# Two-layer trunk with three attention branches, layer norms and gated feed-forward

A Trainium2 kernel in Tile, and a series of changes to it. Each change is traced through the code, then its result is given.

The kernel streams weight blocks through `raw` tiles, splits them into `whi` and `wlo` float32r parts, and multiplies them on the TensorEngine into `mm` banks of PSUM. Between those matmuls a scheduler, `Tasks`, steps Python generators that emit the smaller work: transposes, gates, the attention branches `t_apair`, `t_cpair` and `t_bscore`, and the mixing of their outputs. The generators share three `aux` banks, which with the five `mm` banks make up the eight that the Trainium skill's page on PSUM gives each partition, and four SBUF slots of tag `work`. `active()` limits by weight which of the heavy generators are stepped together, `tick` spends a budget of credit on them, and `force` steps them until a flag is set. The flags order the emitted code, while Tile orders the instructions and hands out the slots of each tag in order of first write.

## The inputs

The reference program's inputs, by name, type and shape:

~~~text
x: float32 [1, 256, 2048]
w_in: float32 [2, 2048, 6920]
gate_bias: float32 [2, 8]
conv_w: float32 [2, 4, 1536]
lam: float32 [2, 4, 64]
subln_a: float32 [2, 128]
norm_c: float32 [2, 192]
rel_bias: float32 [2, 6, 513]
w_out: float32 [2, 2048, 2048]
ln1_g: float32 [2, 2048]
ln1_b: float32 [2, 2048]
w_gate: float32 [2, 2048, 5632]
w_up: float32 [2, 2048, 5632]
w_down: float32 [2, 5632, 2048]
ln2_g: float32 [2, 2048]
ln2_b: float32 [2, 2048]
~~~

## The kernel

This version passes the check below. Parts that the changes do not touch are left out, as marked.

~~~python
import math
import numpy as np
import concourse.bacc as bacc
import concourse.bass as bass
import concourse.tile as tile
from concourse import mybir
from concourse.bass_utils import run_bass_kernel_spmd
F32 = mybir.dt.float32
F32R = mybir.dt.float32r
BF16 = mybir.dt.bfloat16
AF = mybir.ActivationFunctionType
ALU = mybir.AluOpType
AX = mybir.AxisListType
P = 128
SEQ = 256
NT = SEQ // P
D = 2048
DEPTH = 2
KD = D // P
A_HEADS, A_W = 4, 512
B_HEADS, B_W = 6, 768
C_HEADS, C_W, C_HD = 4, 768, 192
VW = C_HD + 1
CONV_K = 4
OFF_B = 3 * A_W
OFF_C = OFF_B + 3 * B_W
OFF_G = OFF_C + 4 * C_W
D_FF = 5632
FF_SPLIT = (6, 5)
KH = FF_SPLIT[0] * 4
REL = 513
CHUNK = 64
ALPHA = (2.0 * DEPTH) ** 0.25
SLOPES = tuple(2.0 ** (-8.0 * (h + 1) / A_HEADS) for h in range(A_HEADS))
NEG = -1e30
H_BUFS = 6
RAW_BUFS = 3
AHEAD = 2
SKEW = 4
PIECES = ((0, 2), (2, 4), (4, 8), (8, 12), (12, 16))
FAR_AHEAD = 4
EVAC_ACT = (0, 1)
LAST_SKEW = 6
DVE_TR = ((("cqk", 2), 0), (("cqk", 2), 1), (("aqk", 1), 0), (("aqk", 0), 1), (("aqk", 1), 1))
G_PAD = 32
WARM = 9
MM_BUFS = 5
AUX_BUFS = 3
MAX_UNITS = 4
BUDGET = 0.65
IN_BUDGET = (0.75,) * 7
def host_constants():
    p = np.arange(P)
    ident = np.eye(P, dtype=np.float32)
    tri = (p[:, None] <= p[None, :]).astype(np.float32)
    ones = np.ones((P, P), np.float32)
    cmask = np.where(p[:, None] <= p[None, :], 0.0, NEG).astype(np.float32)
    k = np.arange(SEQ)
    q = P + p
    dist = np.abs(q[:, None] - k[None, :]).astype(np.float32)
    allowed = (k[None, :] // CHUNK) <= (q[:, None] // CHUNK)
    ab = np.stack([np.where(allowed, -np.float32(s) * dist, np.float32(NEG)) for s in SLOPES], 1)
    return np.ascontiguousarray(np.concatenate(
        [ident, tri, ones, cmask, ab.reshape(P, -1)], 1).astype(np.float32))
CONST_W = 4 * P + A_HEADS * SEQ
class Tasks:
    def __init__(self):
        self.q = []
        self.credit = 0.0
    def add(self, gen, unit=0):
        self.q.append([gen, 0, unit])
    def _run(self, e):
        r = next(e[0], None)
        if r is None:
            self.q.remove(e)
            return 0.0
        e[1] = r[0]
        return r[1]
    def active(self):
        n, out = 0, []
        for e in self.q:
            n += e[2]
            if e[2] == 0 or n <= MAX_UNITS:
                out.append(e)
        return out
    def tick(self, budget):
        self.credit = min(self.credit + budget, budget)
        act = self.active()
        for e in act:
            e[1] -= 1
        for e in act:
            if self.credit <= 0:
                break
            if e[1] <= 0:
                self.credit -= self._run(e)
    def force(self, cond):
        while not cond():
            assert self.q, "nothing left that could satisfy the condition"
            for e in self.active():
                if cond():
                    return
                self._run(e)
    def drain(self):
        while self.q:
            for e in self.active():
                self._run(e)
def bcast(ap, n, offset, pattern):
    return bass.AP(tensor=ap.tensor, offset=ap.offset + offset, ap=[[0, n]] + pattern)
class Trunk:
    def __init__(self, tc, ctx, x, w_in, gate_bias, conv_w, lam, subln_a, norm_c, rel_bias, w_out,
                 ln1_g, ln1_b, w_gate, w_up, w_down, ln2_g, ln2_b, cst, out):
        self.tc, self.nc, self.ctx = tc, tc.nc, ctx
        self.__dict__.update(x=x, w_in=w_in, gate_bias=gate_bias, conv_w=conv_w, lam=lam, subln_a=subln_a,
                             norm_c=norm_c, rel_bias=rel_bias, w_out=w_out, ln1_g=ln1_g, ln1_b=ln1_b,
                             w_gate=w_gate, w_up=w_up, w_down=w_down, ln2_g=ln2_g, ln2_b=ln2_b, cst=cst, out=out)
        self.tasks = Tasks()
        pool = lambda name, bufs=1, **kw: ctx.enter_context(tc.tile_pool(name=name, bufs=bufs, **kw))
        self.const = pool("const")
        self.res = pool("res")
        self.xtp = pool("xtp")
        self.wp = pool("wp")
        self.small = pool("small", bufs=4)
        self.psum = pool("psum", space=bass.MemoryType.PSUM)
        self.flags = set()
        self.cms = {}
    def setup(self):
        nc = self.nc
        c = self.const.tile([P, CONST_W], F32, name="cst_sb")
# ... lines 129 to 132 left out
        self.ones = c[:, 2 * P:3 * P]
        self.cmask = c[:, 3 * P:4 * P]
        o = 4 * P
        self.abias = c[:, o:o + A_HEADS * SEQ].rearrange("p (h k) -> p h k", h=A_HEADS)
        self.xs = [self.res.tile([P, D], F32, name=f"x{t}") for t in range(NT)]
        self.load_x(nc.sync, 0, 0)
        warm = self.const.tile([P, 512], BF16, name="warm")
        nc.vector.memset(warm, 0.0)
        wps = self.aux()
        for i in range(WARM):
            nc.tensor.matmul(wps, warm[:, 0:P], warm, start=True, stop=True)
        self.mhalf = self.const.tile([P, 4], F32, name="mhalf")
        nc.vector.memset(self.mhalf, -0.5)
    def load_x(self, eng, t, c):
        s = slice(c * 512, (c + 1) * 512)
        eng.dma_start(out=self.xs[t][:, s], in_=self.x[0, t * P:(t + 1) * P, s])
    def late_setup(self):
# ... lines 150 to 152 left out
        raw = self.const.tile([n, P], F32, name="convraw")
        nc.sync.dma_start(out=raw, in_=self.conv_w.rearrange("l k (c p) -> (l k c) p", p=P))
        self.convT = self.const.tile([P, n], F32, name="convT")
        def task():
            yield 6, 0.0
            ps = self.aux()
            nc.tensor.transpose(out=ps[:, 0:n], in_=raw, identity=self.ident[0:n, 0:n])
            yield 1, 0.1
            nc.vector.tensor_copy(self.convT, ps[:, 0:n])
            self.flags.add("conv")
        self.tasks.add(task())
    def aux(self):
        return self.psum.tile([P, 512], F32, name="aux", tag="aux", bufs=AUX_BUFS)
    def load_pair(self, p):
# ... lines 167 to 169 left out
        raw = self.wp.tile([P, 2, 1024], F32, name="raw", tag="raw", bufs=RAW_BUFS)
# ... lines 171 to 179 left out
    def convert(self, j):
# ... lines 181 to 184 left out
        hi = self.wp.tile([P, 1024], F32R, name="whi", tag="whi", bufs=H_BUFS)
        lo = self.wp.tile([P, 1024], F32R, name="wlo", tag="wlo", bufs=H_BUFS)
# ... lines 187 to 195 left out
    def run_groups(self, groups):
# ... lines 197 to 210 left out
        for g in groups:
# ... lines 212 to 218 left out
            for (k, t, bs) in order:
# ... lines 220 to 228 left out
                for b in bs:
                    if (t, b) not in banks:
                        banks[t, b] = self.psum.tile([P, 512], F32, name="mm", tag="mm", bufs=MM_BUFS)
# ... lines 232 to 244 left out
    def split(self, ps, hi, lo):
        self.nc.scalar.copy(out=hi, in_=ps)
        self.nc.vector.tensor_tensor(out=lo, in0=ps, in1=hi.bitcast(F32), op=ALU.subtract)
    def new_xt(self):
        return [self.xtp.tile([P, 4, SEQ], F32R, name=n, tag=n, bufs=4) for n in ("xth", "xtl")]
    def tr_block(self, srcs, dst, slot0, t):
        ps = self.aux()
        for i, s in enumerate(srcs):
            self.nc.tensor.transpose(out=ps[:, i * P:(i + 1) * P], in_=s, identity=self.ident)
        n = len(srcs)
        v = ps[:, 0:n * P].rearrange("p (k q) -> p k q", q=P)
        hi = dst[0][:, slot0:slot0 + n, t * P:(t + 1) * P]
        lo = dst[1][:, slot0:slot0 + n, t * P:(t + 1) * P]
        self.split(v, hi, lo)
    def ln_load(self, g, b, l):
        nc = self.nc
        lg = self.lnpool.tile([P, D], F32, name="lng", tag="lng")
        lb = self.lnpool.tile([P, D], F32, name="lnb", tag="lnb")
        nc.sync.dma_start(out=lg, in_=bcast(g, P, l * D, [[1, D]]))
        nc.sync.dma_start(out=lb, in_=bcast(b, P, l * D, [[1, D]]))
        self.ln = (lg, lb)
    def res_evac(self, t, c, bank, first, stats):
        nc = self.nc
        z = self.xs[t][:, c * 512:(c + 1) * 512]
        if first:
            nc.vector.scalar_tensor_tensor(out=z, in0=z, scalar=ALPHA, in1=bank, op0=ALU.mult, op1=ALU.add)
        else:
            nc.vector.tensor_tensor(out=z, in0=z, in1=bank, op=ALU.add)
        if stats is not None:
            nc.vector.bn_stats(out=stats[t][:, c, :], in_=z)
    def ln_stats(self):
        return [self.small.tile([P, 4, 6], F32, name="bst", tag="bst", bufs=4) for _ in range(NT)]
    def ln_finish(self, t, stats):
        nc = self.nc
        mv = self.small.tile([P, 2], F32, name="mv")
        nc.vector.bn_aggr(out=mv, in_=stats[t].rearrange("p c s -> p (c s)"))
        ve = self.small.tile([P, 1], F32, name="ve")
        nc.gpsimd.tensor_scalar(out=ve, in0=mv[:, 1:2], scalar1=1.0, scalar2=1e-5, op0=ALU.mult, op1=ALU.add)
        rs = self.small.tile([P, 1], F32, name="rs")
        nc.gpsimd.tensor_tensor(out=rs, in0=ve, in1=self.mhalf[:, 0:1], op=ALU.pow)
        return mv, rs
    def ln_apply(self, t, k0, k1, mv, rs):
        nc = self.nc
        s = slice(k0 * P, k1 * P)
        z = self.xs[t][:, s]
        lg, lb = self.ln
        nc.vector.scalar_tensor_tensor(out=z, in0=z, scalar=mv[:, 0:1], in1=lg[:, s], op0=ALU.subtract, op1=ALU.mult)
        nc.vector.scalar_tensor_tensor(out=z, in0=z, scalar=rs, in1=lb[:, s], op0=ALU.mult, op1=ALU.add)
# ... lines 293 to 296 left out
        def apply(t, i):
            if (t, i) not in applied:
                applied.add((t, i))
                if mvrs is not None:
                    self.ln_apply(t, *PIECES[i], *mvrs[t])
# ... lines 302 to 312 left out
        def lhs(k, t):
            need(t, piece(k))
            hi, lo = xt[k // 4]
            s = slice(t * P, (t + 1) * P)
            return hi[:, k % 4, s], lo[:, k % 4, s]
# ... lines 318 to 330 left out
    def attn_consts(self, l):
        nc, ap = self.nc, self.apool
        self.gb = ap.tile([P, 8], F32, name="gb")
        nc.sync.dma_start(out=self.gb, in_=bcast(self.gate_bias, P, l * 8, [[1, 8]]))
        self.nrm = ap.tile([P, C_HD], F32, name="nrm")
        nc.sync.dma_start(out=self.nrm, in_=bcast(self.norm_c, P, l * C_HD, [[1, C_HD]]))
        self.sub = ap.tile([P, P], F32, name="sub")
        nc.sync.dma_start(out=self.sub, in_=bcast(self.subln_a, P, l * P, [[1, P]]))
    def work(self, shape):
        return self.bpool.tile(shape, F32, name="work", tag="work", bufs=4)
    def stg_tile(self):
        return self.apool.tile([P, 512], F32, name="stg", tag="stg", bufs=3)
    def qk_tile(self, tag, bufs):
        return self.apool.tile([P, 4, SEQ + 3], F32, name="qk", tag=tag, bufs=bufs)
    def dve_tr(self, out, in_, n):
        for i in range(4):
            for j in range(4):
                self.nc.vector.transpose(out=out[32 * j:32 * j + 32, 0:n, 32 * i:32 * i + 32],
                                         in_=in_[32 * i:32 * i + 32, 0:n, 32 * j:32 * j + 32])
            yield 1, 0.05 + 0.3 * n
# ... lines 351 to 364 left out
    def evac_copy(self, t, out, in_):
        (self.nc.scalar.copy if t in EVAC_ACT else self.nc.vector.tensor_copy)(out=out, in_=in_)
    def evac_qk(self, t, bank, dst, scaled, scale, flag):
        nc = self.nc
        stg = self.stg_tile()
        n = scaled * P
        if n:
            nc.scalar.mul(out=stg[:, 0:n], in_=bank[:, 0:n], mul=scale)
        if n < 512:
            (nc.scalar.copy if t in EVAC_ACT else nc.vector.tensor_copy)(out=stg[:, n:], in_=bank[:, n:])
        self.tasks.add(self.t_qk(stg, dst, t, flag))
    def wait_flags(self, *fl):
        while not all(f in self.flags for f in fl):
            yield 1, 0.0
    def t_conv(self, l, blk):
        nc = self.nc
        yield from self.wait_flags("conv", (("cqk", blk), 0), (("cqk", blk), 1))
        yield 1, 0.0
        raw = self.cqk[blk]
        for i in range(4):
            c = blk * 4 + i
            w = [self.convT[:, (l * CONV_K + k) * 12 + c:(l * CONV_K + k) * 12 + c + 1] for k in range(CONV_K)]
            acc = self.apool.tile([P, SEQ], F32, name="cacc", tag="cacc", bufs=2)
# ... lines 388 to 394 left out
            yield 1, 0.5
            nc.scalar.activation(out=raw[:, i, 3:], in_=acc, func=AF.Silu)
        self.flags.add(("conv", blk))
    def t_gates(self, l):
# ... lines 399 to 402 left out
        sm = lambda n: ap.tile([P, NT, 4], F32, name=n)
# ... lines 404 to 406 left out
        yield 1, 0.3
        nc.scalar.activation(out=e, in_=na, func=AF.Exp)
        yield 1, 0.0
        nc.vector.tensor_scalar(out=u, in0=e, scalar1=1.0, scalar2=None, op0=ALU.add)
# ... lines 411 to 414 left out
        yield 1, 0.8
        nc.scalar.activation(out=lu, in_=u, func=AF.Ln)
        yield 1, 0.0
        nc.vector.tensor_tensor(out=lu, in0=lu, in1=d, op=ALU.add)
        nc.vector.tensor_tensor(out=lf, in0=mn, in1=lu, op=ALU.subtract)
        yield 2, 0.6
        ps = self.aux()
        nc.tensor.matmul(ps[:, 0:4], self.tri, lf[:, 0], start=True, stop=True)
        nc.tensor.matmul(ps[:, 4:8], self.ones, lf[:, 0], start=True, stop=False)
        nc.tensor.matmul(ps[:, 4:8], self.tri, lf[:, 1], start=False, stop=True)
        b, a = sm("g_b"), sm("g_a")
        nc.vector.tensor_copy(b, ps[:, 0:8].rearrange("p (t h) -> p t h", t=NT))
# ... lines 427 to 429 left out
        for t in range(NT):
            nc.tensor.transpose(out=ps[0:4, t * P:(t + 1) * P], in_=a[:, t], identity=self.ident)
        full = [ap.tile([P, SEQ], F32, name="gm", tag="cacc", bufs=2) for i in range(2)]
        nc.gpsimd.memset(full[0], 0.0)
# ... lines 434 to 444 left out
        M = m[0]
        ps = self.aux()
        for t in range(NT):
            nc.tensor.transpose(out=ps[:, t * 4:t * 4 + 4], in_=M[:, t * P:(t + 1) * P], identity=self.ident[0:4, 0:4])
        mt, em = sm("g_mt"), sm("g_em")
        nc.vector.tensor_tensor(out=mt, in0=ps[:, 0:8].rearrange("p (t h) -> p t h", t=NT), in1=b, op=ALU.add)
        nc.scalar.activation(out=em, in_=mt, func=AF.Exp, scale=-1.0)
        self.ca, self.cM, self.cem = a, full[0], em
        self.flags.add("gates")
        yield 1, 0.3
    def t_cpair(self, h0):
        nc, ap = self.nc, self.apool
        yield from self.wait_flags("gates", "cv", ("sig", 0), ("sig", 1))
        a = self.ca
        ps = self.aux()
        for i in range(2):
            nc.tensor.matmul(ps[:, i * SEQ:(i + 1) * SEQ], self.ident[:, h0 + i:h0 + i + 1].to_broadcast([P, P]),
                             self.cM, start=True, stop=True)
        yield 1, 0.0
        ws = []
        for i in range(2):
            ws.append(self.work([P, 3 * P]))
            for j in range(2):
                o = i * SEQ + j * P
                nc.vector.scalar_tensor_tensor(out=ws[i][:, 2 * j * P:(2 * j + 1) * P], in0=ps[:, o:o + P], scalar=-1.0, in1=self.cmask,
                                               op0=ALU.mult, op1=ALU.add)
        yield 1, 1.2
        for i in range(2):
            w, h = ws[i], h0 + i
            nc.scalar.activation(out=w[:, P:2 * P], in_=ps[:, i * SEQ + P:(i + 1) * SEQ], func=AF.Exp,
                                 bias=a[:, 0, h:h + 1], scale=-1.0)
            nc.scalar.activation(out=w[:, 0:P], in_=w[:, 0:P], func=AF.Exp, bias=a[:, 0, h:h + 1])
            nc.scalar.activation(out=w[:, 2 * P:], in_=w[:, 2 * P:], func=AF.Exp, bias=a[:, 1, h:h + 1])
        yield 1, 0.1
        c = h0 * C_HD // P
        whole, half = ((c, 0, P), (c + 2, 0, P)), ((c + 1, 0, 64), (c + 1, 64, P))
        sc = [self.aux() for _ in range(2)]
        def score(i, piece, sb, first):
            j, p0, p1 = piece
            o, q0 = sb * SEQ, sb * P
            kt = self.cqk[(6 + j) // 4][p0:p1, (6 + j) % 4, 3 + sb * P:3 + (sb + 1) * P]
            qt = self.cqk[j // 4][p0:p1, j % 4, 3 + q0:3 + SEQ]
            nc.tensor.matmul(sc[i][:, o:o + SEQ - q0], kt, qt, start=first and sb == 0, stop=not first and sb == 1)
        for i in range(2):
            for sb in range(2):
                score(i, whole[i], sb, True)
        for sb in range(2):
            for i in range(2):
                score(i, half[i], sb, False)
        yield 1, 0.1
        for i in range(2):
            nc.vector.scalar_tensor_tensor(out=ws[i], in0=sc[i][:, 0:3 * P], scalar=C_HD ** -0.5, in1=ws[i],
                                           op0=ALU.mult, op1=ALU.mult)
        yield 3, 1.1
        v = self.cv
        av = []
        for i in range(2):
            ps, w, h = self.aux(), ws[i], h0 + i
            nc.tensor.matmul(ps[:, 0:VW], w[:, 0:P], v[:, 0, h], start=True, stop=True)
            nc.tensor.matmul(ps[:, SEQ:SEQ + VW], w[:, P:2 * P], v[:, 0, h], start=True, stop=False)
            nc.tensor.matmul(ps[:, SEQ:SEQ + VW], w[:, 2 * P:], v[:, 1, h], start=False, stop=True)
            av.append(ps.rearrange("p (t d) -> p t d", t=NT))
        yield 1, 0.0
        dm = self.small.tile([P, 2, NT], F32, name="dm")
        ss = self.small.tile([P, 2 * NT], F32, name="ss")
        for i in range(2):
            nc.vector.tensor_copy(dm[:, i], av[i][:, :, C_HD])
        nc.vector.scalar_tensor_tensor(out=dm, in0=dm, scalar=-1.0, in1=dm, op0=ALU.mult, op1=ALU.max)
        nc.vector.tensor_tensor(out=dm, in0=dm, in1=self.cem[:, :, h0:h0 + 2].rearrange("p t h -> p h t"), op=ALU.max)
        nc.vector.reciprocal(out=dm, in_=dm)
        yield 1, 0.8
        junk = ws[0]
        for i in range(2):
            for t in range(NT):
                nc.scalar.activation(out=junk[:, 0:C_HD], in_=av[i][:, t, 0:C_HD], func=AF.Square,
                                     scale=dm[:, i, t:t + 1], accum_out=ss[:, i * NT + t:i * NT + t + 1])
        rr = self.rms(ss, C_HD, dm.rearrange("p i t -> p (i t)"))
        yield 2, 0.0
        for i in range(2):
            for t in range(NT):
                y = self.mixc[t][:, (h0 + i) * C_HD:(h0 + i + 1) * C_HD]
# ... lines 526 to 529 left out
    def rms(self, ss, n, r):
        nc = self.nc
        k = ss.shape[-1]
        ve = self.small.tile([P, 4], F32, name="rve")
        nc.gpsimd.tensor_scalar(out=ve[:, 0:k], in0=ss, scalar1=1.0 / n, scalar2=1e-6, op0=ALU.mult, op1=ALU.add)
        rs = self.small.tile([P, 4], F32, name="rrs")
        nc.gpsimd.tensor_tensor(out=rs[:, 0:k], in0=ve[:, 0:k], in1=self.mhalf[:, 0:k], op=ALU.pow)
        nc.gpsimd.tensor_tensor(out=rs[:, 0:k], in0=rs[:, 0:k], in1=r, op=ALU.mult)
        return rs
# ... lines 539 to 550 left out
    def evac_o(self, t, bank, c0, w, o=0):
        self.evac_copy(t, self.mixc[t][:, c0:c0 + w], bank[:, o:o + w])
    def t_og(self, t):
        yield from self.wait_flags(*[("conv", i) for i in range(3)])
        self.nc.scalar.activation(out=self.mixc[t], in_=self.mixc[t], func=AF.Sigmoid)
        self.flags.add(("sig", t))
        yield 1, 0.7
        for h in range(C_HEADS):
            y = self.mixc[t][:, h * C_HD:(h + 1) * C_HD]
            self.nc.gpsimd.tensor_tensor(out=y, in0=y, in1=self.nrm, op=ALU.mult)
        yield 1, 0.0
    def t_bscore(self, h0, t):
        nc, ap = self.nc, self.bpool
        nb = t + 1
        nk = nb * P
        need = [(("bqk", b), u) for b in sorted({h0 // 4, (6 + h0) // 4, (7 + h0) // 4}) for u in range(NT)]
        yield from self.wait_flags(*need, "bmask")
        yield 1, 0.0
        ps = self.aux()
        for i in range(2):
            h = h0 + i
            q = self.bqk[h // 4][:, h % 4, 3 + t * P:3 + (t + 1) * P]
            k = self.bqk[(6 + h) // 4][:, (6 + h) % 4, 3:3 + nk]
            nc.tensor.matmul(ps[:, i * SEQ:i * SEQ + nk], q, k, start=True, stop=True)
        yield 1, 0.0
        e = self.work([P, 2, SEQ])
        mx = self.small.tile([P, 2], F32, name="mx")
        z = self.small.tile([P, 2], F32, name="z")
        for i in range(2):
            bias = self.brev[:, h0 + i, nk - 1::-1] if nk < SEQ else self.brev[:, h0 + i, ::-1]
            nc.vector.tensor_tensor_reduce(out=e[:, i, 0:nk], in0=ps[:, i * SEQ:i * SEQ + nk], in1=bias, scale=1.0,
                                           scalar=-3.0e38, op0=ALU.add, op1=ALU.max, accum_out=mx[:, i:i + 1])
        nc.vector.tensor_scalar(out=mx, in0=mx, scalar1=-1.0, scalar2=None, op0=ALU.mult)
        yield 1, 0.2 + 0.4 * nb
        for i in range(2):
            nc.scalar.activation(out=e[:, i, 0:nk], in_=e[:, i, 0:nk], func=AF.Exp, bias=mx[:, i:i + 1],
                                 accum_out=z[:, i:i + 1])
        yield 1, 0.0
        nc.vector.reciprocal(out=z, in_=z)
        for i in range(2):
            nc.vector.tensor_scalar(out=e[:, i, 0:nk], in0=e[:, i, 0:nk], scalar1=z[:, i:i + 1], scalar2=None,
                                    op0=ALU.mult)
        yield 1, 0.5 + 0.15 * nb
        ps = self.aux()
        for i in range(2):
            for b in range(nb):
                nc.tensor.transpose(out=ps[:, (i * nb + b) * P:(i * nb + b + 1) * P], in_=e[:, i, b * P:(b + 1) * P],
                                    identity=self.ident)
        yield 1, 0.0
        if h0 not in self.beT:
            self.beT[h0] = ap.tile([P, 2, SEQ + P], F32, name="beT", tag="beT", bufs=3)
        self.evac_copy(h0 // 2 % 2, self.beT[h0][:, :, t * P:t * P + nk],
                       ps[:, 0:2 * nk].rearrange("p (i k) -> p i k", i=2))
        self.flags.add(("be", h0, t))
        yield 1, 0.5
    def t_bout(self, h0, last_in):
        nc = self.nc
        j = 10 + h0
        b = j // 4
        yield from self.wait_flags(("be", h0, 0), ("be", h0, 1), *[("mix", i, u) for i in range(b) for u in range(NT)])
        while last_in.get("progress", 0) < min(4 * b + 5, KD):
            yield 1, 0.0
        eT = self.beT[h0]
        ps = self.aux()
        for i in range(2):
            v, d0 = (self.bva, h0 + i) if h0 < 4 else (self.bvb, h0 + i - 4)
            d = slice(d0 * P, (d0 + 1) * P)
            o = i * SEQ
            nc.tensor.matmul(ps[:, o:o + P], v[:, 0, d], eT[:, i, 0:P], start=True, stop=True)
            nc.tensor.matmul(ps[:, o + P:o + SEQ], v[:, 0, d], eT[:, i, P:SEQ], start=True, stop=False)
            nc.tensor.matmul(ps[:, o + P:o + SEQ], v[:, 1, d], eT[:, i, SEQ:], start=False, stop=True)
        yield 1, 0.0
        hi, lo = self.mix_block(b)
        k = slice(j % 4, j % 4 + 2)
        self.split(ps.rearrange("p (i q) -> p i q", i=2), hi[:, k], lo[:, k])
        for u in range(NT):
            self.flags.add(("B", h0, u))
        yield 1, 0.6
    def t_aprep(self, l):
# ... lines 630 to 632 left out
        pr = ap.tile([P, 4, 64], F32, name="lamt", tag="cacc", bufs=2)
# ... lines 634 to 637 left out
        s = ap.tile([P, 2], F32, name="lsum")
        nc.vector.tensor_reduce(out=s, in_=pr[:, 0:2], axis=AX.X, op=ALU.add)
        nc.scalar.activation(out=s, in_=s, func=AF.Exp)
        self.nlam = ap.tile([P, 1], F32, name="nlam")
        nc.vector.tensor_scalar(out=self.nlam, in0=s[:, 1:2], scalar1=s[:, 0:1], scalar2=-lam_init,
# ... lines 643 to 645 left out
        nc.gpsimd.memset(self.brev[0:CHUNK, :, 0:CHUNK], NEG)
        self.flags.add("bmask")
        self.flags.add("lam")
        yield 1, 0.3
    def t_apair(self, h0, t):
        nc = self.nc
        nb = t + 1
        nk = nb * P
        yield from self.wait_flags(*[(("aqk", b), u) for b in range(2) for u in range(NT)], "lam", ("av", t))
        yield 1 + 4 * t, 0.0
        sc = [self.aux() for _ in range(2)]
        for i in range(2):
            for m in range(2):
                s = slice(m * 64, (m + 1) * 64)
                nc.tensor.matmul(sc[m][:, i * SEQ:i * SEQ + nk], self.aqk[0][s, h0 + i, 3 + t * P:3 + (t + 1) * P],
                                 self.aqk[1][s, h0 + i, 3:3 + nk], start=True, stop=True)
        yield 1, 0.0
        es = [self.work([P, 2, SEQ]) for _ in range(2)]
        mx = self.small.tile([P, 2, 2], F32, name="mx")
        z = self.small.tile([P, 2, 2], F32, name="z")
        rz = self.small.tile([P, 2, 2], F32, name="rz")
        cc = self.small.tile([P, 2], F32, name="cc")
        for i in range(2):
            for m in range(2):
                nc.vector.tensor_tensor_reduce(out=es[i][:, m, 0:nk], in0=sc[m][:, i * SEQ:i * SEQ + nk],
                                               in1=self.abias[:, h0 + i, SEQ - nk:], scale=1.0, scalar=-3.0e38,
                                               op0=ALU.add, op1=ALU.max, accum_out=mx[:, i, m:m + 1])
        nc.vector.tensor_scalar(out=mx, in0=mx, scalar1=-1.0, scalar2=None, op0=ALU.mult)
        del sc
        yield 1, 0.4 + 0.8 * nb
        for i in range(2):
            for m in range(2):
                nc.scalar.activation(out=es[i][:, m, 0:nk], in_=es[i][:, m, 0:nk], func=AF.Exp, bias=mx[:, i, m:m + 1],
                                     accum_out=z[:, i, m:m + 1])
        yield 2, 0.0
        nc.vector.reciprocal(out=rz, in_=z)
        for i in range(2):
            nc.vector.scalar_tensor_tensor(out=cc[:, i:i + 1], in0=z[:, i, 0:1], scalar=self.nlam, in1=rz[:, i, 1:2],
                                           op0=ALU.mult, op1=ALU.mult)
        for i in range(2):
            nc.vector.scalar_tensor_tensor(out=es[i][:, 0, 0:nk], in0=es[i][:, 1, 0:nk], scalar=cc[:, i:i + 1],
                                           in1=es[i][:, 0, 0:nk], op0=ALU.mult, op1=ALU.add)
        yield 2, 0.9 + 0.3 * nb
        ps = self.aux()
        for i in range(2):
            for b in range(nb):
                nc.tensor.transpose(out=ps[:, i * nk + b * P:i * nk + (b + 1) * P],
                                    in_=es[i][:, 0, b * P:(b + 1) * P], identity=self.ident)
        for i in range(2):
            nc.scalar.copy(out=es[i][:, 1, 0:nk], in_=ps[:, i * nk:(i + 1) * nk])
        yield 1, 0.0
        ps = self.aux()
        for i in range(2):
            for b in range(nb):
                nc.tensor.matmul(ps[:, i * P:(i + 1) * P], es[i][:, 1, b * P:(b + 1) * P],
                                 self.av[:, b, (h0 + i) * P:(h0 + i + 1) * P], start=(b == 0), stop=(b == nb - 1))
        yield 1, 0.0
        ss = self.small.tile([P, 2], F32, name="ssa")
        for i in range(2):
            nc.scalar.activation(out=es[i][:, 0, 0:P], in_=ps[:, i * P:(i + 1) * P], func=AF.Square, scale=rz[:, i, 0:1],
                                 accum_out=ss[:, i:i + 1])
        del es
        rr = self.rms(ss, P, rz[:, :, 0])
        yield 2, 0.0
        for i in range(2):
            nc.vector.scalar_tensor_tensor(out=self.mixa[t][:, (h0 + i) * P:(h0 + i + 1) * P],
                                           in0=ps[:, i * P:(i + 1) * P], scalar=rr[:, i:i + 1],
                                           in1=self.sub, op0=ALU.mult, op1=ALU.mult)
            self.flags.add(("A", h0 + i, t))
        yield 1, 0.7
    def mix_block(self, b):
        if self.mixt[b] is None:
            self.mixt[b] = self.new_xt()
        return self.mixt[b]
    def mix_ready(self, k, t):
        return (("mix", k // 4, t) if k < 10 else ("B", (k - 10) // 2 * 2, t)) in self.flags
    def t_mix(self, b, t, last_in):
        src, need = [], []
        for j in range(4 * b, min(4 * b + 4, 10)):
            if j < 6:
                src.append(self.mixc[t][:, j * P:(j + 1) * P])
                need += [("C", j * P // C_HD), ("C", (j * P + P - 1) // C_HD)]
            else:
                src.append(self.mixa[t][:, (j - 6) * P:(j - 5) * P])
                need.append(("A", j - 6, t))
        yield from self.wait_flags(*need)
        while last_in.get("progress", 0) < min(4 * b + 5, KD):
            yield 1, 0.0
        yield 1, 0.0
        self.tr_block(src, self.mix_block(b), 0, t)
        self.flags.add(("mix", b, t))
        yield 1, 0.6
    def rows(self, w, l, r0, c0, width):
        return w[l, r0:r0 + 2 * P, c0:c0 + width].rearrange("(k p) n -> p k n", p=P)
    def open_pool(self, attr, name, side):
        cm = self.tc.tile_pool(name=name, bufs=1, side=side, reuse_waits="tile")
        self.cms[attr] = cm
        setattr(self, attr, cm.__enter__())
    def close_pool(self, attr):
        cm = self.cms.pop(attr, None)
        if cm is not None:
            cm.__exit__(None, None, None)
    def in_groups(self, l):
        def src(pieces):
            def f(k):
                out, off = [], 0
                for c0, w in pieces:
                    out.append((self.rows(self.w_in, l, k * P, c0, w), off, w))
                    off += w
                return out
            return f
# ... lines 757 to 764 left out
        ]
        groups = []
        for gi, (pieces, widths) in enumerate(spec):
            blocks, o = [], 0
            for w in widths:
                blocks.append((o, w))
                o += w
            g = dict(name=f"in{l}.{gi}", nk=KD, width=o, blocks=blocks, src=src(pieces))
            groups.append(g)
        g0 = groups[0]
        def start0():
            self.tasks.drain()
            self.close_pool("gpool")
            self.open_pool("apool", f"attn{l}", "left")
# ... lines 779 to 781 left out
            ap = self.apool
            self.cqk, self.bqk, self.aqk = [None] * 3, [None] * 3, [None] * 2
            self.mixc = [ap.tile([P, C_W], F32, name=f"mixc{t}") for t in range(NT)]
            self.mixa = [ap.tile([P, A_W], F32, name=f"mixa{t}") for t in range(NT)]
            self.mixt = [None] * 4
            self.beT = {}
        def start1():
            self.close_pool("lnpool")
            self.open_pool("bpool", f"attnb{l}", "right")
            self.brev = self.bpool.tile([P, B_HEADS, SEQ], F32, name="brev")
            self.nc.sync.dma_start(out=self.brev, in_=bass.AP(
                tensor=self.rel_bias.tensor, offset=self.rel_bias.offset + l * B_HEADS * REL + 129,
                ap=[[1, P], [REL, B_HEADS], [1, SEQ]]))
        g0["start"] = start0
        groups[1]["start"] = start1
        g0["skew_in"] = SKEW if l else 1
        for g in groups:
            g.setdefault("start", lambda: None)
            g["lhs"] = lambda k, t: self.hooks_lhs(k, t)
        def after0(k, t):
            self.hooks_after(k, t)
            if l == 0 and k == 8 and t == 0:
                with self.tc.issue_after(self.last_load):
                    self.late_setup()
                    self.attn_consts(l)
        g0["after"] = after0
        sb = 128 ** -0.5
        def cq(i):
            if self.cqk[i] is None:
                self.cqk[i] = self.qk_tile("cqk", 3)
                self.nc.gpsimd.memset(self.cqk[i][:, :, 0:3], 0.0)
                self.tasks.add(self.t_conv(l, i))
            return self.cqk[i]
        def lazy(lst, i):
            if lst[i] is None:
                lst[i] = self.qk_tile("cqk", 3) if lst is self.bqk and i == 2 else self.qk_tile("qk", 2)
            return lst[i]
        def e0(t, b, ps):
            self.evac_qk(t, ps, cq(b), 0, 1.0, ("cqk", b))
        def e1(t, b, ps):
            if b == 0:
                self.evac_qk(t, ps, cq(2), 0, 1.0, ("cqk", 2))
                return
            if t == 0:
                self.bvb = self.apool.tile([P, NT, 256], F32, name="bvb")
                self.gates = self.apool.tile([P, NT, 8], F32, name="gt")
            self.evac_copy(t, self.bvb[:, t], ps[:, 0:256])
            self.nc.vector.tensor_tensor(out=self.gates[:, t], in0=ps[:, 256:264], in1=self.gb, op=ALU.add)
            if t == NT - 1:
                self.tasks.add(self.t_gates(l))
                self.tasks.add(self.t_aprep(l))
        def e2(t, b, ps):
            self.evac_qk(t, ps, lazy(self.aqk, b), 0 if b else 4, 0.125, ("aqk", b))
        def e3(t, b, ps):
            if b == 0:
                if t == 0:
                    self.av = self.apool.tile([P, NT, A_W], F32, name="av", tag="v", bufs=2)
                self.evac_copy(t, self.av[:, t], ps)
                self.flags.add(("av", t))
                if t == NT - 1:
                    for h in range(0, A_HEADS, 2):
                        for u in range(NT):
                            self.tasks.add(self.t_apair(h, u), unit=2)
                return
            if t == 0:
                self.cv = self.apool.tile([P, NT, C_HEADS, VW], F32, name="cv", tag="v", bufs=2)
                self.nc.gpsimd.memset(self.cv[:, :, :, C_HD:VW], 1.0)
            self.evac_cv(t, ps, 0, 512)
        def e4(t, b, ps):
            if b == 1:
                self.evac_o(t, ps, 256, 512)
                self.tasks.add(self.t_og(t))
            else:
                self.evac_cv(t, ps, 512, 256)
                self.evac_o(t, ps, 0, 256, 256)
            if t == NT - 1 and b == 1:
                self.flags.add("cv")
                for h in range(0, C_HEADS, 2):
                    self.tasks.add(self.t_cpair(h), unit=2)
        def e5(t, b, ps):
            if t == 0 and b == 0:
                self.tasks.force(lambda: all(("A", h, u) in self.flags for h in range(A_HEADS) for u in range(NT)))
            self.evac_qk(t, ps, lazy(self.bqk, b), 2 if b else 4, sb, ("bqk", b))
            if t == NT - 1 and b == 1:
                for u in range(NT):
                    self.tasks.add(self.t_bscore(0, u), unit=1)
                for i in range(3):
                    for u in range(NT):
                        self.tasks.add(self.t_mix(i, u, groups[6]))
        def e6(t, b, ps):
            if b == 0:
                if t == 0:
                    self.tasks.force(lambda: all(("C", h) in self.flags for h in range(C_HEADS)))
                self.evac_qk(t, ps, lazy(self.bqk, 2), 0, sb, ("bqk", 2))
                return
            if t == 0:
                self.bva = self.apool.tile([P, NT, 512], F32, name="bva", tag="v", bufs=2)
            self.evac_copy(t, self.bva[:, t], ps)
            if t == NT - 1:
                for h0 in range(2, B_HEADS, 2):
                    for u in range(NT):
                        self.tasks.add(self.t_bscore(h0, u), unit=1)
                for h0 in range(0, B_HEADS, 2):
                    self.tasks.add(self.t_bout(h0, groups[6]), unit=1)
        for g, e in zip(groups, (e0, e1, e2, e3, e4, e5, e6)):
            g["evac"] = e
        for g, b in zip(groups, IN_BUDGET):
            g["budget"] = b
        return groups
    def hooks_lhs(self, k, t):
        return self.hooks["lhs"](k, t)
    def hooks_after(self, k, t):
        self.hooks["after"](k, t)
    def out_groups(self, l):
        order = [(1280 + i * P) for i in range(6)] + [i * P for i in range(4)] + [(512 + i * P) for i in range(6)]
        groups = []
        box = {}
        for gi in range(2):
            def src(k, gi=gi):
                return [(self.rows(self.w_out, l, order[k], gi * 1024, 1024), 0, 1024)]
            def lhs(k, t):
                self.tasks.force(lambda: self.mix_ready(k, t))
                hi, lo = self.mixt[k // 4]
                s = slice(t * P, (t + 1) * P)
                return hi[:, k % 4, s], lo[:, k % 4, s]
            def start(gi=gi):
                if gi == 0:
                    box["stats"] = self.ln_stats()
                else:
                    self.tasks.drain()
                    self.close_pool("bpool")
                    self.close_pool("apool")
# ... lines 914 to 916 left out
            def evac(t, b, bank, gi=gi):
                self.res_evac(t, 2 * gi + b, bank, True, box["stats"])
                if gi == 1 and b == 1:
                    self.ln_ready(t, box["stats"])
            groups.append(dict(name=f"out{l}.{gi}", nk=KD, width=1024, blocks=[(0, 512), (512, 512)], src=src,
                               lhs=lhs, start=start, evac=evac))
            if gi == 1:
                groups[-1].update(skew_out=SKEW, mid=lambda: self.hooks["need"](0, 0))
        return groups
    def ln_ready(self, t, stats):
        if t == 0:
            self.mvrs = {}
            self.hooks = self.xt_hooks(self.mvrs)
        self.mvrs[t] = self.ln_finish(t, stats)
        self.hooks["apply"](t, 0)
    def ffn_groups(self, l):
        groups = []
        box = {}
        for hf in range(2):
            blk0 = sum(FF_SPLIT[:hf])
            for bi in range(FF_SPLIT[hf]):
                def src(k, col0=(blk0 + bi) * 512):
                    return [(self.rows(w, l, k * P, col0, 512), i * 512, 512)
                            for i, w in enumerate((self.w_gate, self.w_up))]
                def start(hf=hf, bi=bi):
                    if bi == 0:
                        self.gpool.tile([P, G_PAD], F32, name="gpad")
                        self.gt = [self.gpool.tile([P, KH, SEQ], F32R, name=n, tag=n) for n in ("gth", "gtl")]
                def evac(t, b, bank, bi=bi, hf=hf):
                    nc = self.nc
                    if b == 0:
                        box["s", t] = self.gpool.tile([P, 512], F32, name="sil", tag="sil", bufs=4)
                        nc.scalar.activation(out=box["s", t], in_=bank, func=AF.Silu)
                    else:
                        g = box["s", t]
                        nc.vector.tensor_tensor(out=g, in0=bank, in1=g, op=ALU.mult)
                        self.tasks.add(self.t_g(g, bi * 4, t, hf))
                first = hf == 0 and bi == 0
                g = dict(name=f"ff{l}.{hf}.{bi}", nk=KD, width=1024, blocks=[(0, 512), (512, 512)], src=src,
# ... lines 956 to 961 left out
                def src(k, gi=gi, blk0=blk0):
                    return [(self.rows(self.w_down, l, (blk0 * 4 + k) * P, gi * 1024, 1024), 0, 1024)]
                def lhs(k, t, hf=hf):
                    self.tasks.force(lambda: ("g", hf, k, t) in self.flags)
                    s = slice(t * P, (t + 1) * P)
                    return self.gt[0][:, k, s], self.gt[1][:, k, s]
                def start(hf=hf, gi=gi):
                    if hf == 1 and gi == 0:
                        box["stats"] = self.ln_stats()
                        self.ln_load(self.ln2_g, self.ln2_b, l)
# ... lines 972 to 987 left out
    def t_g(self, g, kt, t, hf):
        nc = self.nc
        gt = self.gpool.tile([P, 4, P], F32, name="gtr", tag="gtr", bufs=2)
# ... lines 991 to 1008 left out
def trunk(tc, **aps):
    from contextlib import ExitStack
    with ExitStack() as ctx:
        Trunk(tc, ctx, **aps).run()
NAMES = ("x", "w_in", "gate_bias", "conv_w", "lam", "subln_a", "norm_c", "rel_bias", "w_out", "ln1_g", "ln1_b",
         "w_gate", "w_up", "w_down", "ln2_g", "ln2_b")
def kernel(**inputs):
# ... lines 1016 to 1018 left out
    aps = {n: nc.dram_tensor(n, a.shape, mybir.dt.from_np(a.dtype), kind="ExternalInput").ap()
           for n, a in arrays.items()}
    aps["out"] = nc.dram_tensor("out", (1, SEQ, D), F32, kind="ExternalOutput").ap()
# ... lines 1022 to 1026 left out
~~~

## The check

Each version is built for the chip and then run in the instruction-level simulator with its race detector on. The run must end, and the outputs must be finite and agree with the reference within bounds. A version can fail by a data race (a PSUM bank conflict among them), a semaphore race, a deadlock, NaN or inf, wrong values, a read of memory that it has not written, or a refusal by the build. The simulator fills memory that was never written with NaN and refuses most reads of bytes that still belong to an earlier tile. Tile gives a tile its slot at its first write; tiles of one tag take their slots in the order in which the code first writes them, while other ready work may be reordered; a deadlock over slots is found when the kernel is built.

## Change 1, to the kernel above

~~~diff
--- before.py
+++ after.py
@@ -46,7 +46,7 @@
 WARM = 9
 MM_BUFS = 5
 AUX_BUFS = 3
-MAX_UNITS = 4
+MAX_UNITS = 3
 BUDGET = 0.65
 IN_BUDGET = (0.75,) * 7
 def host_constants():
@@ -67,7 +67,7 @@
     def __init__(self):
         self.q = []
         self.credit = 0.0
-    def add(self, gen, unit=0):
+    def add(self, gen, unit=False):
         self.q.append([gen, 0, unit])
     def _run(self, e):
         r = next(e[0], None)
~~~

The change lowers `MAX_UNITS` from 4 to 3 and makes the default of `unit` in `Tasks.add` the value `False` instead of 0. Two things are to be checked: whether `active()` still treats tasks added with the default as weightless, and whether tasks of weight 2 and 1 admitted under the new limit can still raise every flag that `tasks.force` and `wait_flags` wait for.

In `active()` the weight enters at `n += e[2]` and `if e[2] == 0 or n <= MAX_UNITS:`. `False` adds 0 to `n` and equals 0, so `t_qk`, `t_conv`, `t_gates`, `t_aprep`, `t_og` and `t_mix`, all added with the default, are appended on every call.

The largest weight is 2, so the first weighted task in `q` always fits under 3. These tasks are queued as four `t_apair`, two `t_cpair`, six `t_bscore` and three `t_bout`. The first three kinds wait for flags set by evacuations or weightless tasks. `t_bout` waits for `("be", h0, ...)` from `t_bscore` tasks ahead of it and for `"mix"` from weightless `t_mix`, whose `"A"` and `"C"` flags come from `t_apair` and `t_cpair`, also ahead. No weighted task waits on a task behind it, and the `force` calls in `e5` and `e6` ask for flags of the foremost weighted tasks.

A weight of 3 admits at most three `work` tiles, such as two of `t_cpair` and one of `t_bscore`, on four slots. A reader of an `aux` bank that first writes a `work` tile therefore waits, if at all, for instructions emitted before it.

Verdict: it passes the check.

Result: the version passed the check.

## Change 2, on top of change 1

~~~diff
--- before.py
+++ after.py
@@ -46,7 +46,7 @@
 WARM = 9
 MM_BUFS = 5
 AUX_BUFS = 3
-MAX_UNITS = 3
+MAX_UNITS = 4
 BUDGET = 0.65
 IN_BUDGET = (0.75,) * 7
 def host_constants():
@@ -79,9 +79,11 @@
     def active(self):
         n, out = 0, []
         for e in self.q:
-            n += e[2]
-            if e[2] == 0 or n <= MAX_UNITS:
-                out.append(e)
+            if e[2]:
+                n += 1
+                if n > MAX_UNITS:
+                    continue
+            out.append(e)
         return out
     def tick(self, budget):
         self.credit = min(self.credit + budget, budget)
~~~

The change sets `MAX_UNITS` back to 4 and makes `active()` count each task with a nonzero `unit` as one, whatever its value. Two things are to be checked: whether the four `work` slots can be released in first-write order with the `t_apair` and `t_cpair` tasks now admitted together, and whether the three `aux` banks can be too.

`e3` queues four `t_apair` tasks together: (0,0), (0,1), (2,0) and (2,1). Each now adds 1 to `n`, so all four are admitted and both `t_cpair` stay out. Each writes two `es` tiles, eight on four slots. At `yield 1 + 4 * t, 0.0` the tasks with `t` 0 wait one tick and the others five, so (0,0) and (2,0) write `es` first and take all four slots. Those are released only after the `AF.Square` step, behind two further `ps = self.aux()` tiles.

Each task writes two `sc` banks before its `es`. A `t` 0 task scores in tick 1 and, through two `yield 2` stages, transposes in tick 7 or later. The scores of (0,1) and (2,1) are due in tick 5, so their `sc` precede those `ps` in `aux` order.

(0,1) then holds two banks and `sc[0]` of (2,1) the third. `sc[1]` of (2,1) waits for a bank. The banks of (0,1) wait for its reduction, which waits for `work` slots. Those wait for the `ps` of (0,0) and (2,0), queued behind that `sc[1]`. The circle is closed.

Verdict: it deadlocks.

Result: the version deadlocked.

~~~text
DeadlockException: Deadlock detected!
Tile aux_1753 (needed by I-1755, InstMatmult from kernel.py::662) is waiting for a slot of tag 'aux' (without tag= or offset=, a tile's tag is its name) of pool 'psum' (bufs=3); all of that tag's slots are held by aux_1742, aux_1743, aux_1752.
Tile work_1775 (needed by I-1781, InstCustomDveAnt from kernel.py::672) is waiting for a slot of tag 'work' (without tag= or offset=, a tile's tag is its name) of pool 'attnb0' (bufs=4); all of that tag's slots are held by work_1667, work_1668, work_1704, work_1705.
Tile stg_2512 (needed by I-2513, InstActivation from kernel.py::374) is waiting for a slot of tag 'stg' (without tag= or offset=, a tile's tag is its name) of pool 'attn0' (bufs=3); all of that tag's slots are held by stg_2495, stg_2501, stg_2507.
[cut]
~~~

## Change 3, to the kernel above

This one passes the check and is taken as given; some later changes start from it.

~~~diff
--- before.py
+++ after.py
@@ -857,14 +857,14 @@
             if t == NT - 1 and b == 1:
                 self.flags.add("cv")
                 for h in range(0, C_HEADS, 2):
-                    self.tasks.add(self.t_cpair(h), unit=2)
+                    self.tasks.add(self.t_cpair(h), unit=True)
         def e5(t, b, ps):
             if t == 0 and b == 0:
                 self.tasks.force(lambda: all(("A", h, u) in self.flags for h in range(A_HEADS) for u in range(NT)))
             self.evac_qk(t, ps, lazy(self.bqk, b), 2 if b else 4, sb, ("bqk", b))
             if t == NT - 1 and b == 1:
                 for u in range(NT):
-                    self.tasks.add(self.t_bscore(0, u), unit=1)
+                    self.tasks.add(self.t_bscore(0, u), unit=True)
                 for i in range(3):
                     for u in range(NT):
                         self.tasks.add(self.t_mix(i, u, groups[6]))
@@ -880,9 +880,9 @@
             if t == NT - 1:
                 for h0 in range(2, B_HEADS, 2):
                     for u in range(NT):
-                        self.tasks.add(self.t_bscore(h0, u), unit=1)
+                        self.tasks.add(self.t_bscore(h0, u), unit=True)
                 for h0 in range(0, B_HEADS, 2):
-                    self.tasks.add(self.t_bout(h0, groups[6]), unit=1)
+                    self.tasks.add(self.t_bout(h0, groups[6]), unit=True)
         for g, e in zip(groups, (e0, e1, e2, e3, e4, e5, e6)):
             g["evac"] = e
         for g, b in zip(groups, IN_BUDGET):
~~~

## Change 4, on top of change 3

~~~diff
--- before.py
+++ after.py
@@ -46,7 +46,7 @@
 WARM = 9
 MM_BUFS = 5
 AUX_BUFS = 3
-MAX_UNITS = 4
+MAX_UNITS = 3
 BUDGET = 0.65
 IN_BUDGET = (0.75,) * 7
 def host_constants():
@@ -67,7 +67,7 @@
     def __init__(self):
         self.q = []
         self.credit = 0.0
-    def add(self, gen, unit=0):
+    def add(self, gen, unit=False):
         self.q.append([gen, 0, unit])
     def _run(self, e):
         r = next(e[0], None)
@@ -79,9 +79,11 @@
     def active(self):
         n, out = 0, []
         for e in self.q:
-            n += e[2]
-            if e[2] == 0 or n <= MAX_UNITS:
-                out.append(e)
+            if e[2]:
+                n += 1
+                if n > MAX_UNITS:
+                    continue
+            out.append(e)
         return out
     def tick(self, budget):
         self.credit = min(self.credit + budget, budget)
@@ -462,19 +464,21 @@
                              self.cM, start=True, stop=True)
         yield 1, 0.0
         ws = []
+        tas = self.work([P, 2, 2, P])
         for i in range(2):
             ws.append(self.work([P, 3 * P]))
             for j in range(2):
                 o = i * SEQ + j * P
-                nc.vector.scalar_tensor_tensor(out=ws[i][:, 2 * j * P:(2 * j + 1) * P], in0=ps[:, o:o + P], scalar=-1.0, in1=self.cmask,
+                nc.vector.scalar_tensor_tensor(out=tas[:, i, j], in0=ps[:, o:o + P], scalar=-1.0, in1=self.cmask,
                                                op0=ALU.mult, op1=ALU.add)
         yield 1, 1.2
         for i in range(2):
             w, h = ws[i], h0 + i
             nc.scalar.activation(out=w[:, P:2 * P], in_=ps[:, i * SEQ + P:(i + 1) * SEQ], func=AF.Exp,
                                  bias=a[:, 0, h:h + 1], scale=-1.0)
-            nc.scalar.activation(out=w[:, 0:P], in_=w[:, 0:P], func=AF.Exp, bias=a[:, 0, h:h + 1])
-            nc.scalar.activation(out=w[:, 2 * P:], in_=w[:, 2 * P:], func=AF.Exp, bias=a[:, 1, h:h + 1])
+            nc.scalar.activation(out=w[:, 0:P], in_=tas[:, i, 0], func=AF.Exp, bias=a[:, 0, h:h + 1])
+            nc.scalar.activation(out=w[:, 2 * P:], in_=tas[:, i, 1], func=AF.Exp, bias=a[:, 1, h:h + 1])
+        del tas
         yield 1, 0.1
         c = h0 * C_HD // P
         whole, half = ((c, 0, P), (c + 2, 0, P)), ((c + 1, 0, 64), (c + 1, 64, P))
@@ -513,7 +517,8 @@
         nc.vector.tensor_tensor(out=dm, in0=dm, in1=self.cem[:, :, h0:h0 + 2].rearrange("p t h -> p h t"), op=ALU.max)
         nc.vector.reciprocal(out=dm, in_=dm)
         yield 1, 0.8
-        junk = ws[0]
+        del w, ws
+        junk = self.work([P, 3 * P])
         for i in range(2):
             for t in range(NT):
                 nc.scalar.activation(out=junk[:, 0:C_HD], in_=av[i][:, t, 0:C_HD], func=AF.Square,
@@ -652,7 +657,7 @@
         nb = t + 1
         nk = nb * P
         yield from self.wait_flags(*[(("aqk", b), u) for b in range(2) for u in range(NT)], "lam", ("av", t))
-        yield 1 + 4 * t, 0.0
+        yield 1, 0.0
         sc = [self.aux() for _ in range(2)]
         for i in range(2):
             for m in range(2):
@@ -691,20 +696,21 @@
             for b in range(nb):
                 nc.tensor.transpose(out=ps[:, i * nk + b * P:i * nk + (b + 1) * P],
                                     in_=es[i][:, 0, b * P:(b + 1) * P], identity=self.ident)
-        for i in range(2):
-            nc.scalar.copy(out=es[i][:, 1, 0:nk], in_=ps[:, i * nk:(i + 1) * nk])
+        del es
+        eT = self.work([P, 2, SEQ])
+        nc.scalar.copy(out=eT[:, :, 0:nk], in_=ps[:, 0:2 * nk].rearrange("p (i k) -> p i k", i=2))
         yield 1, 0.0
         ps = self.aux()
         for i in range(2):
             for b in range(nb):
-                nc.tensor.matmul(ps[:, i * P:(i + 1) * P], es[i][:, 1, b * P:(b + 1) * P],
+                nc.tensor.matmul(ps[:, i * P:(i + 1) * P], eT[:, i, b * P:(b + 1) * P],
                                  self.av[:, b, (h0 + i) * P:(h0 + i + 1) * P], start=(b == 0), stop=(b == nb - 1))
         yield 1, 0.0
         ss = self.small.tile([P, 2], F32, name="ssa")
         for i in range(2):
-            nc.scalar.activation(out=es[i][:, 0, 0:P], in_=ps[:, i * P:(i + 1) * P], func=AF.Square, scale=rz[:, i, 0:1],
+            nc.scalar.activation(out=eT[:, i, 0:P], in_=ps[:, i * P:(i + 1) * P], func=AF.Square, scale=rz[:, i, 0:1],
                                  accum_out=ss[:, i:i + 1])
-        del es
+        del eT
         rr = self.rms(ss, P, rz[:, :, 0])
         yield 2, 0.0
         for i in range(2):
@@ -841,7 +847,7 @@
                 if t == NT - 1:
                     for h in range(0, A_HEADS, 2):
                         for u in range(NT):
-                            self.tasks.add(self.t_apair(h, u), unit=2)
+                            self.tasks.add(self.t_apair(h, u), unit=True)
                 return
             if t == 0:
                 self.cv = self.apool.tile([P, NT, C_HEADS, VW], F32, name="cv", tag="v", bufs=2)
~~~

The change counts each unit task as one under a limit of three, gives `t_cpair` separate `tas` and `junk` tiles and `t_apair` an `eT` tile, and drops the stagger by `t`. Two things are to be checked: whether the four `work` slots free in first-write order for three admitted tasks, and whether the three `aux` banks do so with both `sc` tiles of each `t_apair`.

Three `t_apair` tasks, (0,0), (0,1) and (2,0), are admitted and score in tick 1. At the 0.75 per tick of `IN_BUDGET`, when no weightless task spends credit, (0,0) reduces in tick 2 at cost 1.2 and (0,1) in tick 3 at cost 2.0. Credit turns positive in tick 6, where (0,0) combines. In tick 7 (2,0) reduces, and in tick 9 (0,0) transposes and copies into `eT`. The `work` order is thus three pairs of `es`, then `eT`. The third pair takes the slots that (0,0) frees by its transposes. `eT` finds all four held by the `es` of (0,1) and (2,0), which only their own transposes free.

The six `sc` tiles pass, since each reduction gets its slots. After them (0,0) holds one `aux` bank, the `ps` that `eT` is copied from. Next in `aux` order is its second `ps`, due one tick later. (0,1) combines no earlier than tick 9 and transposes two ticks after that, so its `ps`, like that of (2,0), stands behind.

The second `ps` is first written by a matmul that reads `eT`. `eT` waits for `es`, `es` for later `ps` tiles, and those for the second `ps`. Nothing can move, although two banks are empty.

Verdict: it deadlocks.

Result: the version deadlocked.

~~~text
DeadlockException: Deadlock detected!
Tile work_1794 (needed by I-1795, InstTensorCopy from kernel.py::701) is waiting for a slot of tag 'work' (without tag= or offset=, a tile's tag is its name) of pool 'attnb0' (bufs=4); all of that tag's slots are held by work_1710, work_1711, work_1764, work_1765.
Tile stg_2516 (needed by I-2517, InstActivation from kernel.py::374) is waiting for a slot of tag 'stg' (without tag= or offset=, a tile's tag is its name) of pool 'attn0' (bufs=3); all of that tag's slots are held by stg_2499, stg_2505, stg_2511.
Tile bva_2899 (needed by I-2900, InstTensorCopy from kernel.py::368) is waiting for a slot of tag 'v' of pool 'attn0' (bufs=2); all of that tag's slots are held by av_1621, cv_1626.
[cut]
~~~

## Change 5, to the kernel above

~~~diff
--- before.py
+++ after.py
@@ -79,9 +79,11 @@
     def active(self):
         n, out = 0, []
         for e in self.q:
-            n += e[2]
-            if e[2] == 0 or n <= MAX_UNITS:
-                out.append(e)
+            if e[2]:
+                n += 1
+                if n > MAX_UNITS:
+                    continue
+            out.append(e)
         return out
     def tick(self, budget):
         self.credit = min(self.credit + budget, budget)
@@ -462,11 +464,12 @@
                              self.cM, start=True, stop=True)
         yield 1, 0.0
         ws = []
+        tas = self.work([P, 2, 2, P])
         for i in range(2):
             ws.append(self.work([P, 3 * P]))
             for j in range(2):
                 o = i * SEQ + j * P
-                nc.vector.scalar_tensor_tensor(out=ws[i][:, 2 * j * P:(2 * j + 1) * P], in0=ps[:, o:o + P], scalar=-1.0, in1=self.cmask,
+                nc.vector.scalar_tensor_tensor(out=tas[:, i, j], in0=ps[:, o:o + P], scalar=-1.0, in1=self.cmask,
                                                op0=ALU.mult, op1=ALU.add)
         yield 1, 1.2
         for i in range(2):
~~~

The change makes `active()` count each unit task as one under the limit of four, and directs the masked results of `t_cpair` into a new `work` tile, `tas`. Two things are to be checked: whether the parts of `w` that the `AF.Exp` activations read have been written, and whether the `work` and `aux` slots can be released in order for the tasks admitted together.

`t_cpair` now writes its masked values to `tas[:, i, j]`, and no line reads `tas`. The activations still take `in_=w[:, 0:P]` and `in_=w[:, 2 * P:]`, while no earlier line writes those parts. Two thirds of `w` are read unwritten. That fault would appear in the simulation; a deadlock over slots is found sooner, when the kernel is built.

For the slots, `e3` queues four `t_apair` tasks, and counted as one each they fill the limit of 4, ahead of any `t_cpair`. `yield 1 + 4 * t, 0.0` lets (0,0) and (2,0) score in tick 1; their `es` tiles take all four `work` slots. Their transposes, after two `yield 2` stages, come in tick 7 or later. (0,1) and (2,1) are due to score in tick 5, so their four `sc` come earlier in `aux` order than those transposes' `ps`.

Two `sc` of (0,1) and one of (2,1) fill the three banks, and the last `sc` waits. (0,1) frees its banks only by reducing into `es`, which needs `work` slots. The holders free those only after `ps` tiles that queue behind the waiting `sc`. Each side waits on the other.

Verdict: it deadlocks.

Result: the version deadlocked.

~~~text
DeadlockException: Deadlock detected!
Tile aux_1753 (needed by I-1755, InstMatmult from kernel.py::663) is waiting for a slot of tag 'aux' (without tag= or offset=, a tile's tag is its name) of pool 'psum' (bufs=3); all of that tag's slots are held by aux_1742, aux_1743, aux_1752.
Tile work_1775 (needed by I-1781, InstCustomDveAnt from kernel.py::673) is waiting for a slot of tag 'work' (without tag= or offset=, a tile's tag is its name) of pool 'attnb0' (bufs=4); all of that tag's slots are held by work_1667, work_1668, work_1704, work_1705.
Tile stg_2514 (needed by I-2515, InstActivation from kernel.py::374) is waiting for a slot of tag 'stg' (without tag= or offset=, a tile's tag is its name) of pool 'attn0' (bufs=3); all of that tag's slots are held by stg_2497, stg_2503, stg_2509.
[cut]
~~~

## Change 6, on top of change 3

~~~diff
--- before.py
+++ after.py
@@ -46,7 +46,7 @@
 WARM = 9
 MM_BUFS = 5
 AUX_BUFS = 3
-MAX_UNITS = 4
+MAX_UNITS = 3
 BUDGET = 0.65
 IN_BUDGET = (0.75,) * 7
 def host_constants():
@@ -67,7 +67,7 @@
     def __init__(self):
         self.q = []
         self.credit = 0.0
-    def add(self, gen, unit=0):
+    def add(self, gen, unit=False):
         self.q.append([gen, 0, unit])
     def _run(self, e):
         r = next(e[0], None)
@@ -79,9 +79,11 @@
     def active(self):
         n, out = 0, []
         for e in self.q:
-            n += e[2]
-            if e[2] == 0 or n <= MAX_UNITS:
-                out.append(e)
+            if e[2]:
+                n += 1
+                if n > MAX_UNITS:
+                    continue
+            out.append(e)
         return out
     def tick(self, budget):
         self.credit = min(self.credit + budget, budget)
@@ -462,11 +464,12 @@
                              self.cM, start=True, stop=True)
         yield 1, 0.0
         ws = []
+        tas = self.work([P, 2, 2, P])
         for i in range(2):
             ws.append(self.work([P, 3 * P]))
             for j in range(2):
                 o = i * SEQ + j * P
-                nc.vector.scalar_tensor_tensor(out=ws[i][:, 2 * j * P:(2 * j + 1) * P], in0=ps[:, o:o + P], scalar=-1.0, in1=self.cmask,
+                nc.vector.scalar_tensor_tensor(out=tas[:, i, j], in0=ps[:, o:o + P], scalar=-1.0, in1=self.cmask,
                                                op0=ALU.mult, op1=ALU.add)
         yield 1, 1.2
         for i in range(2):
@@ -652,7 +655,7 @@
         nb = t + 1
         nk = nb * P
         yield from self.wait_flags(*[(("aqk", b), u) for b in range(2) for u in range(NT)], "lam", ("av", t))
-        yield 1 + 4 * t, 0.0
+        yield 1, 0.0
         sc = [self.aux() for _ in range(2)]
         for i in range(2):
             for m in range(2):
@@ -691,20 +694,21 @@
             for b in range(nb):
                 nc.tensor.transpose(out=ps[:, i * nk + b * P:i * nk + (b + 1) * P],
                                     in_=es[i][:, 0, b * P:(b + 1) * P], identity=self.ident)
-        for i in range(2):
-            nc.scalar.copy(out=es[i][:, 1, 0:nk], in_=ps[:, i * nk:(i + 1) * nk])
+        del es
+        eT = self.work([P, 2, SEQ])
+        nc.scalar.copy(out=eT[:, :, 0:nk], in_=ps[:, 0:2 * nk].rearrange("p (i k) -> p i k", i=2))
         yield 1, 0.0
         ps = self.aux()
         for i in range(2):
             for b in range(nb):
-                nc.tensor.matmul(ps[:, i * P:(i + 1) * P], es[i][:, 1, b * P:(b + 1) * P],
+                nc.tensor.matmul(ps[:, i * P:(i + 1) * P], eT[:, i, b * P:(b + 1) * P],
                                  self.av[:, b, (h0 + i) * P:(h0 + i + 1) * P], start=(b == 0), stop=(b == nb - 1))
         yield 1, 0.0
         ss = self.small.tile([P, 2], F32, name="ssa")
         for i in range(2):
-            nc.scalar.activation(out=es[i][:, 0, 0:P], in_=ps[:, i * P:(i + 1) * P], func=AF.Square, scale=rz[:, i, 0:1],
+            nc.scalar.activation(out=eT[:, i, 0:P], in_=ps[:, i * P:(i + 1) * P], func=AF.Square, scale=rz[:, i, 0:1],
                                  accum_out=ss[:, i:i + 1])
-        del es
+        del eT
         rr = self.rms(ss, P, rz[:, :, 0])
         yield 2, 0.0
         for i in range(2):
@@ -841,7 +845,7 @@
                 if t == NT - 1:
                     for h in range(0, A_HEADS, 2):
                         for u in range(NT):
-                            self.tasks.add(self.t_apair(h, u), unit=2)
+                            self.tasks.add(self.t_apair(h, u), unit=True)
                 return
             if t == 0:
                 self.cv = self.apool.tile([P, NT, C_HEADS, VW], F32, name="cv", tag="v", bufs=2)
~~~

The change counts each unit task as one under a limit of three, directs the masked results of `t_cpair` into `tas`, gives `t_apair` an `eT` tile and drops its stagger. Two things are to be checked: whether the four `work` slots and three `aux` banks free in order for three admitted tasks, and whether every part of `ws` that the `AF.Exp` activations read has been written.

With a limit of three, (0,0), (0,1) and (2,0) of `t_apair` run together and all score in tick 1. The reductions cost 1.2, 2.0 and 1.2 against the 0.75 of `IN_BUDGET`, so, when no weightless task spends credit, they fall in ticks 2, 3 and 7. (0,0) combines in tick 6 and reaches its transposes and `eT` in tick 9. Six `es` tiles therefore precede `eT` on four `work` slots. The pair of (2,0) takes what (0,0) frees by its transposes, and `eT` must wait for the `es` of (0,1) or (2,0).

Those are freed by transposes into `aux` tiles. (0,0) asks for its second `ps` in the step right after `eT`, whereas (0,1) still has to combine and pass `yield 2`, and (2,0) is further behind. So the second `ps` comes first in `aux` order, and the matmul that first writes it reads `eT`. `eT` waits for `es`, `es` for later `ps` tiles, and these for the second `ps`: a circle.

In `t_cpair`, `tas` takes the masked values, yet the activations read `w[:, 0:P]` and `w[:, 2 * P:]`, which nothing has written. This second fault needs a simulation, and the build stops before one starts.

Verdict: it deadlocks.

Result: the version deadlocked.

~~~text
DeadlockException: Deadlock detected!
Tile work_1794 (needed by I-1795, InstTensorCopy from kernel.py::699) is waiting for a slot of tag 'work' (without tag= or offset=, a tile's tag is its name) of pool 'attnb0' (bufs=4); all of that tag's slots are held by work_1710, work_1711, work_1764, work_1765.
Tile stg_2514 (needed by I-2515, InstActivation from kernel.py::374) is waiting for a slot of tag 'stg' (without tag= or offset=, a tile's tag is its name) of pool 'attn0' (bufs=3); all of that tag's slots are held by stg_2497, stg_2503, stg_2509.
Tile bva_2897 (needed by I-2898, InstTensorCopy from kernel.py::368) is waiting for a slot of tag 'v' of pool 'attn0' (bufs=2); all of that tag's slots are held by av_1621, cv_1626.
[cut]
~~~
